# Split-precision F32R Gram products for keys and queries in the gated delta rule, with the operand, norm and ga0 buffers rearranged to fit

A Trainium2 kernel in Tile, reviewed for correctness before it was run.

## The reference

~~~python
import jax, jax.numpy as jnp
from jax import lax
import numpy as np
D_MODEL = 2048
BATCH = 1
SEQ = 256
DEPTH = 1
N_HEADS = 16
HEAD_DIM = 128
D_LIN = N_HEADS * HEAD_DIM
CONV_QKV = 4
CHUNK = 64
POOL_WINDOWS = (2, 4, 8, 16)
N_POOL_GROUPS = len(POOL_WINDOWS)
D_POOL = D_MODEL
POOL_GROUP_DIM = D_POOL // N_POOL_GROUPS
D_FF = 5632
CONV_FFN = 3
EPS = 1e-6
D_IN_PROJ = 4 * D_LIN + 2 * N_HEADS + D_POOL + 2 * D_MODEL
kernel_name = "hybrid_gdn_pool_convglu_trunk"
def rmsnorm(x, w):
    xf = x.astype(jnp.float32)
    y = xf * lax.rsqrt(jnp.mean(xf * xf, axis=-1, keepdims=True) + EPS)
    return (y * w.astype(jnp.float32)).astype(x.dtype)
def l2norm(x):
    xf = x.astype(jnp.float32)
    return xf * lax.rsqrt(jnp.sum(xf * xf, axis=-1, keepdims=True) + EPS)
def causal_dwconv(x, w):
    width = w.shape[0]
    seq = x.shape[1]
    xp = jnp.pad(x, ((0, 0), (width - 1, 0), (0, 0)))
    y = xp[:, 0:seq] * w[0]
    for j in range(1, width):
        y = y + xp[:, j:j + seq] * w[j]
    return y
def gated_delta_rule(q, k, v, g, beta):
    f32 = jnp.float32
    q, k, v, g, beta = (t.astype(f32) for t in (q, k, v, g, beta))
    bsz, seq, nh, dk = q.shape
    dv = v.shape[-1]
    pad = (-seq) % CHUNK
    if pad:
        q, k, v = (jnp.pad(t, ((0, 0), (0, pad), (0, 0), (0, 0))) for t in (q, k, v))
        g, beta = (jnp.pad(t, ((0, 0), (0, pad), (0, 0))) for t in (g, beta))
    n_chunks = (seq + pad) // CHUNK
    def to_chunks(t):
        return t.reshape(bsz, n_chunks, CHUNK, nh, t.shape[-1]).transpose(0, 3, 1, 2, 4)
    q, k, v = to_chunks(q), to_chunks(k), to_chunks(v)
    g = g.reshape(bsz, n_chunks, CHUNK, nh).transpose(0, 3, 1, 2)
    beta = beta.reshape(bsz, n_chunks, CHUNK, nh).transpose(0, 3, 1, 2)
    g = jnp.cumsum(g, axis=-1)
    tril = jnp.tril(jnp.ones((CHUNK, CHUNK), dtype=bool))
    strict = jnp.tril(jnp.ones((CHUNK, CHUNK), dtype=bool), k=-1)
    diff = g[..., :, None] - g[..., None, :]
    decay = jnp.exp(jnp.where(tril, diff, -jnp.inf))
    k_beta = k * beta[..., None]
    v_beta = v * beta[..., None]
    lmat = jnp.where(strict, jnp.einsum('bhnid,bhnjd->bhnij', k_beta, k) * decay, 0.0)
    amat = lmat + jnp.eye(CHUNK, dtype=f32)
    rhs = jnp.concatenate([v_beta, k_beta * jnp.exp(g)[..., None]], axis=-1)
    sol = lax.linalg.triangular_solve(amat, rhs, left_side=True, lower=True, unit_diagonal=True)
    u_val = sol[..., :dv]
    w_cum = sol[..., dv:]
    attn_intra = jnp.einsum('bhnid,bhnjd->bhnij', q, k) * decay
    q_decay = q * jnp.exp(g)[..., None]
    k_to_end = k * jnp.exp(g[..., -1:] - g)[..., None]
    chunk_decay = jnp.exp(g[..., -1])
    xs = tuple(jnp.moveaxis(t, 2, 0) for t in (u_val, w_cum, q_decay, attn_intra, k_to_end, chunk_decay))
    def step(state, inp):
        u_c, w_c, qd_c, at_c, ke_c, dec_c = inp
        v_new = u_c - jnp.einsum('bhcd,bhdv->bhcv', w_c, state)
        o_c = jnp.einsum('bhcd,bhdv->bhcv', qd_c, state) + jnp.einsum('bhij,bhjv->bhiv', at_c, v_new)
        state = state * dec_c[..., None, None] + jnp.einsum('bhcd,bhcv->bhdv', ke_c, v_new)
        return state, o_c
    state0 = jnp.zeros((bsz, nh, dk, dv), dtype=f32)
    _, o = lax.scan(step, state0, xs)
    o = o.transpose(1, 0, 3, 2, 4).reshape(bsz, n_chunks * CHUNK, nh, dv)
    return o[:, :seq]
def causal_multiscale_pool(u):
    seq = u.shape[1]
    uf = u.astype(jnp.float32)
    cs = jnp.pad(jnp.cumsum(uf, axis=1), ((0, 0), (1, 0), (0, 0), (0, 0)))
    t = jnp.arange(seq)
    outs = []
    for gi, win in enumerate(POOL_WINDOWS):
        hi = cs[:, 1:, gi]
        lo = cs[:, jnp.maximum(t + 1 - win, 0), gi]
        cnt = jnp.minimum(t + 1, win).astype(jnp.float32)
        outs.append((hi - lo) / cnt[None, :, None])
    pooled = jnp.stack(outs, axis=2)
    return (pooled - uf).astype(u.dtype)
def setup_inputs(seed: int = 0) -> dict:
    key = jax.random.key(seed)
    ks = jax.random.split(key, 20)
    f32 = jnp.float32
    def nrm(k, shape, scale):
        return jax.random.normal(k, shape, f32) * scale
    def gain(k, shape):
        return 1.0 + 0.02 * jax.random.normal(k, shape, f32)
    x = jax.random.normal(ks[0], (BATCH, SEQ, D_MODEL), f32)
    a_init = jax.random.uniform(ks[4], (DEPTH, N_HEADS), f32, 1.0, 16.0)
    dt = jnp.exp(jax.random.uniform(ks[5], (DEPTH, N_HEADS), f32, np.log(1e-3), np.log(1e-1)))
    dt_bias = dt + jnp.log(-jnp.expm1(-dt))
    return {
        "x": x,
        "norm_mix_w": gain(ks[1], (DEPTH, D_MODEL)),
        "w_in": nrm(ks[2], (DEPTH, D_MODEL, D_IN_PROJ), D_MODEL ** -0.5),
        "conv_qkv_w": nrm(ks[3], (DEPTH, CONV_QKV, 3 * D_LIN), CONV_QKV ** -0.5),
        "a_log": jnp.log(a_init),
        "dt_bias": dt_bias,
        "gdn_norm_w": gain(ks[6], (DEPTH, HEAD_DIM)),
        "pool_w": nrm(ks[7], (DEPTH, N_POOL_GROUPS, POOL_GROUP_DIM, POOL_GROUP_DIM), POOL_GROUP_DIM ** -0.5),
        "pool_scale": gain(ks[8], (DEPTH, D_POOL)),
        "w_out": nrm(ks[9], (DEPTH, D_MODEL, D_MODEL), D_MODEL ** -0.5),
        "norm_ffn_w": gain(ks[10], (DEPTH, D_MODEL)),
        "w_up": nrm(ks[11], (DEPTH, D_MODEL, 2 * D_FF), D_MODEL ** -0.5),
        "conv_ffn_w": nrm(ks[12], (DEPTH, CONV_FFN, D_FF), CONV_FFN ** -0.5),
        "conv_ffn_b": nrm(ks[13], (DEPTH, D_FF), 0.02),
        "w_down": nrm(ks[14], (DEPTH, D_FF, D_MODEL), D_FF ** -0.5),
        "norm_final_w": gain(ks[15], (D_MODEL,)),
    }
def reference(x, norm_mix_w, w_in, conv_qkv_w, a_log, dt_bias, gdn_norm_w, pool_w, pool_scale,
              w_out, norm_ffn_w, w_up, conv_ffn_w, conv_ffn_b, w_down, norm_final_w):
    bsz, seq, _ = x.shape
    splits = np.cumsum([D_LIN, D_LIN, D_LIN, D_LIN, N_HEADS, N_HEADS, D_POOL, D_MODEL]).tolist()
    for l in range(DEPTH):
        h = rmsnorm(x, norm_mix_w[l])
        proj = jnp.einsum('bsd,de->bse', h, w_in[l])
        q, k, v, z, b_raw, a_raw, p_in, g_a, g_b = jnp.split(proj, splits, axis=-1)
        qkv = jax.nn.silu(causal_dwconv(jnp.concatenate([q, k, v], axis=-1), conv_qkv_w[l]))
        q, k, v = jnp.split(qkv, 3, axis=-1)
        q = l2norm(q.reshape(bsz, seq, N_HEADS, HEAD_DIM)) * (HEAD_DIM ** -0.5)
        k = l2norm(k.reshape(bsz, seq, N_HEADS, HEAD_DIM))
        v = v.reshape(bsz, seq, N_HEADS, HEAD_DIM)
        beta = jax.nn.sigmoid(b_raw.astype(jnp.float32))
        g_log = -jnp.exp(a_log[l].astype(jnp.float32)) * jax.nn.softplus(
            a_raw.astype(jnp.float32) + dt_bias[l].astype(jnp.float32))
        o = gated_delta_rule(q, k, v, g_log, beta).astype(x.dtype)
        o = rmsnorm(o, gdn_norm_w[l]) * jax.nn.silu(z.reshape(bsz, seq, N_HEADS, HEAD_DIM))
        y_a = o.reshape(bsz, seq, D_LIN)
        pooled = causal_multiscale_pool(p_in.reshape(bsz, seq, N_POOL_GROUPS, POOL_GROUP_DIM))
        y_b = jnp.einsum('bsgc,gcd->bsgd', pooled, pool_w[l]).reshape(bsz, seq, D_POOL) * pool_scale[l]
        mixed = jax.nn.sigmoid(g_a) * y_a + jax.nn.sigmoid(g_b) * y_b
        x = x + jnp.einsum('bsd,de->bse', mixed, w_out[l])
        h = rmsnorm(x, norm_ffn_w[l])
        gate, up = jnp.split(jnp.einsum('bsd,df->bsf', h, w_up[l]), 2, axis=-1)
        gate = causal_dwconv(gate, conv_ffn_w[l]) + conv_ffn_b[l]
        x = x + jnp.einsum('bsf,fd->bsd', jax.nn.gelu(gate, approximate=False) * up, w_down[l])
    return rmsnorm(x, norm_final_w)
_drawn_inputs = setup_inputs
def setup_inputs(seed=0):
    import zlib
    import numpy as np
    out = dict(_drawn_inputs(seed))
    spreads = {}
    factors = {'norm_mix_w': 3.73,
     'gdn_norm_w': 26.761,
     'pool_scale': 22.147,
     'norm_ffn_w': 15.191,
     'conv_ffn_b': 21.378,
     'norm_final_w': 7.545}
    for name, (base, spread) in spreads.items():
        noise = np.random.default_rng([zlib.crc32(name.encode()), seed]).standard_normal(out[name].shape)
        drawn = base * np.exp(spread * noise) if base else spread * noise
        out[name] = __import__('jax').numpy.asarray(drawn.astype(out[name].dtype))
    for name, factor in factors.items():
        out[name] = (out[name] * factor).astype(out[name].dtype)
    return out
~~~

## The kernel before

This version passed the check below.

Parts that the change does not touch are left out, as marked.

~~~python
from contextlib import ExitStack
from itertools import chain
import concourse.bass as bass
import concourse.tile as tile
from concourse import bass_utils, mybir
from concourse._compat import with_exitstack
F32 = mybir.dt.float32
F32R = mybir.dt.float32r
I32 = mybir.dt.int32
AF = mybir.ActivationFunctionType
ALU = mybir.AluOpType
P = 128
S = 256
D = 2048
NH = 16
KD = D // P
DFF = 5632
KF = DFF // P
EPS = 1e-6
WINDOWS = (2, 4, 8, 16)
PAD = 16
NB = 128 + PAD + 128
C_Q, C_K, C_V, C_Z = 0, 2048, 4096, 6144
C_B, C_P, C_GA, C_GB = 8192, 8224, 10272, 12320
B0 = 32
NR = P // B0
AHEAD = 2
WAIT = 5
LATE = (26, 24, 22, 18)
NEVER = -1e30
# ... lines 31 to 51 left out
):
    nc = tc.nc
    mm = nc.tensor.matmul
    cpool = ctx.enter_context(tc.tile_pool(name="cpool", bufs=1))
    big = ctx.enter_context(tc.tile_pool(name="big", bufs=1))
    wpool = ctx.enter_context(tc.tile_pool(name="wpool", bufs=3))
    dpool = ctx.enter_context(tc.tile_pool(name="dram", bufs=2, space=bass.MemoryType.DRAM))
    psm = ctx.enter_context(tc.tile_pool(name="psm", bufs=4, space=bass.MemoryType.PSUM))
    psg = ctx.enter_context(tc.tile_pool(name="psg", bufs=4, space=bass.MemoryType.PSUM))
# ... lines 61 to 64 left out
    def pg(shape=(P, 512)):
        return psg.tile(list(shape), F32, tag="g", name=nm("psg"))
# ... lines 67 to 69 left out
    UP_PARTS = ("T1", "11", "T2", "21", "T3", "22", "T4")
    KQ_FIRST = ("T1", 5, "11", 6, "T2", 7)
    KQ_MIDDLE = ("21", "T3", "22")
    KQ_THEN = (2, "T4", 3, 4, 5, 6, 7)
# ... lines 74 to 95 left out
    NUP = DFF // 512
    TWO = (1, 2, 3, 4, 5, 6, 7, 9)
# ... lines 98 to 100 left out
    TAIL = 3
# ... lines 102 to 135 left out
    DEEP = ((first_part(1, "T4") + 2, first_part(6, "T3"), "hhi5"),
# ... lines 137 to 163 left out
    SEVEN = ((8, 9, 10, 7), (7, 8, 9, 10))
    PRODUCTS = ("11", "T1", "22", "T3", "T2", "21", "T4")
    DIRECT = [c for c in range(KF // 4) if c not in SEVEN[0]]
    LAST = DIRECT[-2:]
# ... lines 168 to 193 left out
    FIVE, FOUR = (1, 2, 3, 4, 5), (1, 3, 4, 6)
# ... lines 195 to 205 left out
    HALVES = 2
# ... lines 207 to 210 left out
    def load_part(n, k):
        if n == len(loads):
# ... lines 213 to 215 left out
            loads.append(wpool.tile(list(srcs[n].shape), F32, tag="raw", name=nm("raw"), bufs=4))
# ... lines 217 to 219 left out
    UP_BUFFER = {"11": 0, "T1": 1, "T2": 1, "T3": 0, "21": 2, "22": 3, "T4": 1}
    UP_HOMES = ((("xt0", "xt1", "xt2", "xt3"), ("hhi8", "hlo8", "hhi9", "hlo9")),
                (("xt0", "xt2", "xt1", "xt3"), ("hhi6", "hlo6", "hhi7", "hlo7")))
    KQ_HOMES = ("crow", "mv", "pu", "pa")
    def quad_load(c, n):
        ch, i = n // 4, (1, 0, 3, 2)[n % 4]
        if isinstance(c, tuple):
            home = mp.tile([P, 2, 512], F32, tag=KQ_HOMES[i], name=nm("quad"))
        else:
            home = fp.tile([P, 2, 512], F32, tag=UP_HOMES[1 - c % 2][ch][i], name=nm("quad"))
# ... lines 230 to 238 left out
    ORDER = ("11", "12", "22", "21")
# ... lines 240 to 243 left out
    def next_quarter():
        if asked:
            g, i = asked.pop(0)
            half, chunk, what, home = g // 4, SEVEN[g // 4][g % 4], ORDER[i], homes[g][i]
            r = (fp if home[:2] == "xt" else big).tile([P, 2, 512], F32, tag=home, name=nm("quad"))
# ... lines 249 to 261 left out
    def high_half(n, k):
        if k == 0:
            made.append(tuple(wpool.tile([P, 2, 512], F32R, tag=tag, name=nm(tag)) for tag in ("whi", "wlo")))
# ... lines 265 to 275 left out
    def begin(n):
        while len(made) < min(len(srcs), n):
# ... lines 278 to 289 left out
            if fourth and fourth[0] % 4 == 3:
                hi = fp.tile(shape, F32R, tag=fourth[1], name=nm("whi"))
            else:
                fourth = None
                hi = wpool.tile(shape, F32R, tag="whi", name=nm("whi")) if keep is None else \
# ... lines 295 to 303 left out
            else:
                if fourth:
                    lo = fp.tile(shape, F32R, tag="s", name=nm("wlo"))
                else:
                    lo = wpool.tile(shape, F32R, tag="wlo", name=nm("wlo")) if keep is None else \
# ... lines 309 to 329 left out
    def pm1():
        return psm.tile([P, 512], F32, tag="m", name=nm("psm"))
# ... lines 332 to 350 left out
    def pair_product(bank, what, tokens, sums):
# ... lines 352 to 363 left out
        if what == "T1":
            bank["own"] = cpool.tile([P, 512], F32, tag="sqj", name=nm("own"))
# ... lines 366 to 368 left out
        elif what == "T2":
            bank["u"] = mp.tile([P, 512], F32, tag="dec0", name=nm("u"))
            nc.vector.tensor_tensor(bank["u"], a[:, 1], bank["own"], op=ALU.add)
        elif what == "T3":
            nc.vector.tensor_tensor(b[:, 1], a[:, 1], bank["own"], op=ALU.add)
    def high_first(uses, w, first=False):
        for n in range(2):
            for kk in range(2):
# ... lines 377 to 398 left out
    def merged(ps, dst):
        for f in range(4):
            low_half = fp.tile([P, S], F32, tag="lh", bufs=3, name=nm("lh"))
# ... lines 402 to 414 left out
    ones = cpool.tile([P, P], F32, name="ones")
    nc.gpsimd.memset(ones, 1.0)
    ident = cpool.tile([P, P], F32, name="ident")
    nc.gpsimd.affine_select(ident, ones, pattern=[[-1, P]], compare_op=ALU.is_equal, fill=0.0, base=0,
                            channel_multiplier=1)
    epsx = cpool.tile([P, 2], F32, name="epsx")
# ... lines 421 to 426 left out
    def mtile(i, shape, dt, name):
        return big.tile(shape, dt, tag=f"m{i}", name=name)
    mix = tc.tile_pool(name="mix", bufs=1)
    mp = mix.__enter__()
    nmrows = mp.tile([KD, P], F32, tag="w1", name="nmrows")
    rows = nc.scalar.dma_start(nmrows, norm_mix_w[0].rearrange("(r p) -> r p", p=P))
    first = cpool.tile([P, 1], F32, name="first")
# ... lines 434 to 447 left out
    nmw = cpool.tile([P, KD], F32, name="nmw")
    def features(name):
        whole_ = [big.tile([P, 4, 2, S], F32R, tag=f"x{i}", name=f"{name}{i}") for i in (0, 3)]
        first_, last_ = ([w[:, 2 * j : 2 * j + 2] for j in range(2)] for w in whole_)
        between = [big.tile([P, 2, 2, S], F32R, tag=f"x{i}", name=f"{name}{i}") for i in ("1a", "1b", "2a", "2b")]
# ... lines 453 to 471 left out
    ssq4 = cpool.tile([P, 2, 4], F32, tag="ssq4", name="ssq4a")
    def square_x(c):
        for t in range(2):
            junk = cpool.tile([P, 512], F32, tag="sqj", name=nm("junk"))
# ... lines 476 to 526 left out
    NV = 16 + KF
    V_FFN, V_CB = 0, 16
    vrows = mp.tile([NV, P], F32, tag="th", name="vrows")
    cqrows = mp.tile([96, 2, P], F32, tag="cy", bufs=2, name="cqrows")
    cfrows = mp.tile([66, 2, P], F32, tag="cy", bufs=2, name="cfrows")
    alb = cpool.tile([P, NH], F32, name="alb")
    dtb = cpool.tile([P, NH], F32, name="dtb")
    gwb = mp.tile([P, P], F32, name="gwb")
# ... lines 535 to 544 left out
    vec = cpool.tile([P, NV], F32, name="vec")
# ... lines 546 to 548 left out
    cqw = cpool.tile([P, 192], F32, name="cqw")
# ... lines 550 to 553 left out
    cfw = cpool.tile([P, 132], F32, name="cfw")
# ... lines 555 to 558 left out
    def scales(g):
        psb = mp.tile([P, 512], F32, tag="psb", name=nm("psb"))
# ... lines 561 to 564 left out
    def rstd_rows(ssq, dst):
        ms = cpool.tile([P, 2], F32, name=nm("ms"))
        nc.vector.tensor_scalar(ms, ssq, 1.0 / D, EPS, op0=ALU.mult, op1=ALU.add)
        rs = cpool.tile([P, 2], F32, name=nm("rs"))
# ... lines 569 to 572 left out
        for t in range(2):
            dg = cpool.tile([P, P], F32, tag="diag", bufs=2, name=nm("diag"))
# ... lines 575 to 578 left out
    ssq = cpool.tile([P, 2], F32, name="ssq")
    nc.vector.tensor_reduce(ssq, ssq4, axis=mybir.AxisListType.X, op=ALU.add)
    rs1 = rstd_rows(ssq, None)
    rsh = cpool.tile([P, 2], F32, name="rsh")
    nc.vector.tensor_scalar(rsh, rs1, 0.5, None, op0=ALU.mult)
    rsq = cpool.tile([P, 2], F32, name="rsq")
    nc.vector.tensor_scalar(rsq, rs1, 0.25, None, op0=ALU.mult)
    tri = mp.tile([P, P], F32, name="tri")
    nc.gpsimd.affine_select(tri, ones, pattern=[[1, P]], compare_op=ALU.is_ge, fill=0.0, base=0,
                            channel_multiplier=-1)
    low = mp.tile([P, P], F32, name="low")
    nc.gpsimd.affine_select(low, ones, pattern=[[-1, P]], compare_op=ALU.is_gt, fill=0.0, base=0,
                            channel_multiplier=1)
    idb = mp.tile([P, 8, B0], F32, name="idb")
# ... lines 593 to 597 left out
    tio = mp.tile([P, PAD], F32, name="tio")
    nc.gpsimd.iota(tio, pattern=[[1, PAD]], base=1, channel_multiplier=0, allow_small_or_imprecise_dtypes=True)
    icnt = mp.tile([P, 4, PAD], F32, name="icnt")
# ... lines 601 to 603 left out
    idh = mp.tile([P, P], F32, name="idh")
    nc.vector.tensor_scalar(idh, ident, 0.5, None, op0=ALU.mult)
    id2 = mp.tile([64, 32], F32, name="id2")
    nc.vector.tensor_tensor(id2, ident[:64, 0:32], ident[:64, 32:64], op=ALU.add)
    sel = mp.tile([P, 4, 32], F32, name="sel")
# ... lines 609 to 617 left out
    bat = mp.tile([64, 2, S], F32, tag="w2", name="bat")
# ... lines 619 to 623 left out
    bas = mp.tile([P, 2, 32], F32, name="bas")
    for t in range(2):
        nc.vector.tensor_scalar(bas[:, t, :], pbt[:, t, :], rs1[:, t : t + 1], None, op0=ALU.mult)
    beta = mp.tile([P, 2, NH], F32, name="beta")
    nc.scalar.activation(beta, bas[:, :, 0:NH], AF.Tanh, scale=0.5)
    nc.vector.tensor_scalar(beta, beta, 0.5, 0.5, op0=ALU.mult, op1=ALU.add)
    av = mp.tile([P, 2, NH], F32, name="av")
    nc.vector.tensor_tensor(av, bas[:, :, NH : 2 * NH], dtb.unsqueeze(1).to_broadcast([P, 2, NH]), op=ALU.add)
    na = mp.tile([P, 2, NH], F32, name="na")
    nc.vector.tensor_scalar(na, av, -1.0, None, op0=ALU.mult)
    nc.vector.tensor_tensor(na, na, av, op=ALU.min)
    uu = mp.tile([P, 2, NH], F32, name="uu")
    nc.scalar.activation(uu, na, AF.Exp)
    s1 = mp.tile([P, 2, NH], F32, name="s1")
# ... lines 638 to 640 left out
    s2 = mp.tile([P, 2, NH], F32, name="s2")
    nc.vector.tensor_tensor(s2, s1, s1, op=ALU.mult)
    lp = mp.tile([P, 2, NH], F32, name="lp")
# ... lines 644 to 650 left out
    ea = mp.tile([P, NH], F32, name="ea")
    nc.scalar.activation(ea, alb, AF.Exp)
    nc.vector.tensor_scalar(ea, ea, -1.0, None, op0=ALU.mult)
    glog = mp.tile([P, 2, NH], F32, name="glog")
    nc.vector.tensor_tensor(glog, lp, ea.unsqueeze(1).to_broadcast([P, 2, NH]), op=ALU.mult)
    mid = mp.tile([P, P], F32, tag="jk", name="mid")
    nc.vector.tensor_scalar(mid, tri, tri[:, 63:64], None, op0=ALU.subtract)
    crs = mp.tile([NH, 2, P], F32, name="crs")
    crd = dpool.tile([4, 4 * S], F32, tag="crd", bufs=1, name="crd")
    ncum = mp.tile([P, 2, NH], F32, name="ncum")
    tail = mp.tile([P, NH], F32, name="tail")
    head = mp.tile([P, NH], F32, name="head")
    nhead = mp.tile([P, NH], F32, name="nhead")
    def running_sums():
# ... lines 665 to 674 left out
        psd = pg([P, NH])
        mm(psd, low, glog[:, 0, :], start=True, stop=True)
        nc.scalar.activation(tail, psd, AF.Exp)
        psh = pg([P, NH])
# ... lines 679 to 681 left out
    bands = mp.tile([P, NB], F32, name="bands")
    Ta = mp.tile([P, 8, P], F32, name="T")
    TTa = mp.tile([P, 8, P], F32, name="TT")
    def fixed_parts():
        win = WINDOWS[3]
        nc.gpsimd.memset(bands, 0.5 / win)
        nc.vector.tensor_scalar(bands[:, 0:PAD], icnt[:, 3, :], 0.5, None, op0=ALU.mult)
        for cs in (slice(0, P + PAD), slice(P + PAD, NB)):
            b = bands[:, cs]
            n = cs.stop - cs.start
            nc.gpsimd.affine_select(b, b, pattern=[[1, n]], compare_op=ALU.is_ge, fill=0.0, base=0,
                                    channel_multiplier=-1)
            nc.gpsimd.affine_select(b, b, pattern=[[-1, n]], compare_op=ALU.is_ge, fill=0.0, base=win - 1,
                                    channel_multiplier=1)
            nc.vector.tensor_tensor(b[:, 0:P], b[:, 0:P], idh, op=ALU.subtract)
        nc.gpsimd.memset(Ta, 0.0)
        nc.gpsimd.memset(TTa, 0.0)
    half = mp.tile([P, 2, 1], F32, name="half")
# ... lines 700 to 702 left out
    SH = 3
    vrow = dpool.tile([4, SH + S, 512], F32, tag="vrow", bufs=1, name="vrow")
    zr = mp.tile([P, 2, 512], F32, tag="mv", name="zr")
# ... lines 706 to 709 left out
    def evict(ps, by=None):
        by = rs1 if by is None else by
        e = mp.tile([P, 2, 512], F32, tag="ev", bufs=1, name=nm("ev"))
# ... lines 713 to 715 left out
    def v_taps(g):
        taps = []
        for n, tag in enumerate(("sz", "yb")):
            tp = mp.tile([P, 2, 512], F32, tag=tag, name=nm("taps"))
            for i in range(2):
                with tc.issue_after(last_load[0]):
                    nc.sync.dma_start(tp[:, i, :], conv_qkv_w[0, 2 * n + i, C_V + 512 * g : C_V + 512 * g + 512]
                                      .partition_broadcast(P))
                taps.append(tp[:, i, :].unsqueeze(1).to_broadcast([P, 2, 512]))
# ... lines 725 to 728 left out
    def v_moved(e, g, vt):
# ... lines 730 to 732 left out
        for j in (1, 2, 3):
            m = mp.tile([P, 2, 512], F32, name=nm("mv"), **(dict(tag="cy", bufs=2) if j < 3 else dict(tag="mv")))
            nc.sync.dma_start(m, vrow[g, SH - j : SH - j + S, :].rearrange("(t p) d -> p t d", p=P))
            moved_of[g].append(m)
    def v_conv(g, vt):
# ... lines 738 to 743 left out
        th = mp.tile([P, 2, 512], F32, tag="th", name=nm("th"))
        nc.scalar.activation(th, vt, AF.Tanh)
        yield
        nc.vector.scalar_tensor_tensor(vt, th, 1.0, vt, op0=ALU.add, op1=ALU.mult)
        yield
    def conv_silu(e, kind, g, dst):
        pts = turned(e)
        y = mp.tile([P, 4, S], F32, tag="cy", bufs=2, name=nm("cy"))
        for f in range(4):
            r = kind * 16 + 4 * g + f
            gs = pts[f // 2][:, f % 2, :]
            def w(j):
# ... lines 756 to 763 left out
        th = mp.tile([P, 4, S], F32, tag="th", name=nm("th"))
        nc.scalar.activation(th, y, AF.Tanh)
        yield
        k_conv.append(nc.vector.scalar_tensor_tensor(dst, th, 1.0, y, op0=ALU.add, op1=ALU.mult).ins)
    k_conv = []
    convs = []
    def along(steps, pieces):
        next(pieces, None)
        for _ in steps:
            yield
            next(pieces, None)
    ending = []
    def gdn(g, kq, vt, conv, res):
        ga0 = mp.tile([P, 4, 512], F32, tag="ga0", name=nm("ga0"))
        ga1 = mp.tile([P, 4, 256], F32, tag="ga1", name=nm("ga1"))
        ssk = mp.tile([P, 2, 4], F32, tag="ssk", name=nm("ssk"))
        nk = mp.tile([P, 2, 4], F32, tag="nk", name=nm("nk"))
        sj = mp.tile([P, 2, 4], F32, tag="sj", name=nm("sj"))
        st = mp.tile([P, 4], F32, tag="st", name=nm("st"))
        dec0 = mp.tile([P, 4, P], F32, tag="dec0", name=nm("dec0"))
        dec1 = mp.tile([P, 4, P], F32, tag="dec1", name=nm("dec1"))
        crow = mp.tile([P, 4, 2, P], F32, tag="crow", name=nm("crow"))
        with tc.issue_after(last_load[0]):
            nc.sync.dma_start(crow.rearrange("p h t i -> p (h t i)"), crd[g].partition_broadcast(P))
        yield
        def later_rows(hp):
            d = crow[:, 2 * hp : 2 * hp + 2].rearrange("p h t i -> p (h t) i")
            nc.gpsimd.affine_select(d, d, pattern=[[0, 4], [1, P]], compare_op=ALU.is_ge, fill=NEVER, base=0,
                                    channel_multiplier=-1)
        later_rows(0)
        yield
        for hp in range(2):
            for h in (2 * hp, 2 * hp + 1):
                for t, dec in ((0, dec0), (1, dec1)):
                    nc.scalar.activation(dec[:, h, :], crow[:, h, t, :], AF.Exp,
                                         bias=ncum[:, t, 4 * g + h : 4 * g + h + 1])
            if hp == 0:
                later_rows(1)
            yield
        for hp in range(2):
            h0 = 2 * hp
            hs = slice(h0, h0 + 2)
            grams = []
            for h in (h0, h0 + 1):
                pg0 = pg()
                mm(pg0, kq[:, h, 0, 0:P], kq[:, h, :, :], start=True, stop=True)
                pg1 = pg([P, 2, P])
                mm(pg1, kq[:, h, 0, P:S], kq[:, h, :, P:S], start=True, stop=True)
                jk = mp.tile([P, P], F32, tag="jk", name=nm("jk"))
                for t, src in ((0, pg0[:, 0:P]), (1, pg1[:, 0, :])):
                    nc.vector.tensor_tensor_reduce(jk, src, ident, scale=1.0, scalar=0.0, op0=ALU.mult,
                                                   op1=ALU.add, accum_out=ssk[:, t, h : h + 1])
                grams.append((pg0, pg1))
                yield
            nc.vector.tensor_scalar(ssk[:, :, hs], ssk[:, :, hs], EPS, None, op0=ALU.add)
            nc.gpsimd.tensor_tensor(nk[:, :, hs], ssk[:, :, hs], half.to_broadcast([P, 2, 2]), op=ALU.pow)
            nc.vector.reciprocal(sj[:, :, hs], ssk[:, :, hs])
            nc.vector.tensor_tensor(sj[:, :, hs], sj[:, :, hs], beta[:, :, 4 * g + h0 : 4 * g + h0 + 2], op=ALU.mult)
            nc.vector.tensor_tensor(st[:, hs], sj[:, 0, hs], tail[:, 4 * g + h0 : 4 * g + h0 + 2], op=ALU.mult)
            for h in (h0, h0 + 1):
                pg0, pg1 = grams[h - h0]
                own, next_half = slice(0, P), slice(P, S)
                ga0h = ga0[:, h, :].rearrange("p (a s) -> p a s", a=2)
                pg0h = pg0.rearrange("p (a s) -> p a s", a=2)
                nc.vector.scalar_tensor_tensor(ga0h[:, :, own], pg0h[:, :, own], sj[:, 0, h : h + 1],
                                               dec0[:, h, :].unsqueeze(1).to_broadcast([P, 2, P]),
                                               op0=ALU.mult, op1=ALU.mult)
                nc.scalar.activation(ga0h[:, :, next_half], pg0h[:, :, next_half], AF.Copy, scale=st[:, h : h + 1])
                nc.vector.scalar_tensor_tensor(ga1[:, h, :].rearrange("p (a s) -> p a s", a=2),
                                               pg1, sj[:, 1, h : h + 1],
                                               dec1[:, h, :].unsqueeze(1).to_broadcast([P, 2, P]),
                                               op0=ALU.mult, op1=ALU.mult)
                yield
        def lt(h, t):
            return ga0[:, h, 0:P] if t == 0 else ga1[:, h, 0:P]
        cdd = dpool.tile([8, P, B0], F32, tag="cdd", name=nm("cdd"))
        for r in range(NR):
            rs = slice(B0 * r, B0 * (r + 1))
            for t, gt in ((0, ga0), (1, ga1)):
                nc.sync.dma_start(cdd[4 * t : 4 * t + 4, rs, :].rearrange("q p i -> p q i"), gt[rs, :, rs])
        lb = mp.tile([P, B0, B0], F32, tag="dec0", name=nm("lb"))
        for cq in range(4):
            nc.sync.dma_start(lb[32 * cq : 32 * cq + 32], cdd.rearrange("q (r j) i -> (q r) j i", j=B0))
        yield
        q2 = kq[:, :, 1, :]
        nc.scalar.activation(q2, q2, AF.Square)
        yield
        qx = kq[:, :, 0, :]
        nc.vector.transpose(qx, q2)
        yield
        qp = mp.tile([P, 32], F32, tag="qp", name=nm("qp"))
        nc.vector.tensor_reduce(qp.rearrange("p (h c) -> p h c", h=4), qx.rearrange("p h (c j) -> p h c j", j=32), axis=mybir.AxisListType.X,
                                op=ALU.add)
        yield
        for _ in range(WAIT - 3 + LATE[g]):
            yield
        tb = mp.tile([P, 8, B0], F32, tag="tb", name=nm("tb"))
        tmp = mp.tile([P, 8, B0], F32, tag="tmp", name=nm("tmp"))
        with tc.issue_after(last_split[0]):
            nc.vector.tensor_copy(tb, idb)
        for j in range(B0 - 1):
            n = j // 4 + 1
            tv = tmp[:, :n, j + 1 :]
            nc.vector.tensor_tensor(tv, lb[:, j, j + 1 :].unsqueeze(1).to_broadcast([P, n, B0 - 1 - j]),
                                    tb[:, :n, j : j + 1].to_broadcast([P, n, B0 - 1 - j]), op=ALU.mult)
            nc.vector.tensor_tensor(tb[:, :n, j + 1 :], tb[:, :n, j + 1 :], tv, op=ALU.subtract)
            if j % 3 == 2:
                yield
        tbd = dpool.tile([32, 8, 4, B0], F32, tag="tbd", name=nm("tbd"))
        for cq in range(4):
            nc.sync.dma_start(tbd[:, :, cq, :], tb[32 * cq : 32 * cq + 32])
        for r in range(NR):
            rs = slice(B0 * r, B0 * (r + 1))
            nc.sync.dma_start(TTa[rs, :, rs], tbd.rearrange("(q r) m a i -> r (m a) q i", q=8)[r])
        yield
        for _ in conv:
# ... lines 880 to 885 left out
        for r in range(NR):
            rs = slice(B0 * r, B0 * (r + 1))
            nc.vector.transpose(Ta[rs, :, rs], TTa[rs, :, rs])
        yield
        while g == 3 and not ending:
            yield
        if g == 3:
# ... lines 893 to 898 left out
        T = [Ta.rearrange("p (t h) c -> p t h c", t=2)[:, :, 2 * hp : 2 * hp + 2] for hp in range(2)]
        TT = [TTa.rearrange("p (t h) c -> p t h c", t=2)[:, :, 2 * hp : 2 * hp + 2] for hp in range(2)]
        pairs = [(slice(o, o + 32), slice(o + 32, o + 64)) for o in (0, 64)]
        U = []
        for hp in range(2):
            pu = pg([P, 2, 2, 32])
            for t, i in probs:
                for lo, up in pairs:
                    mm(pu[up, t, i, :], lt(2 * hp + i, t)[lo, up], T[hp][lo, t, i, lo], start=True, stop=True)
            u = mp.tile([P, 2, 2, 32], F32, tag="U", bufs=2, name=nm("U"))
            for lo, up in pairs:
                nc.scalar.copy(u[up], pu[up])
            U.append(u)
        pn = pg([P, 4, 2, 4])
        mm(pn.rearrange("p h t c -> p (h t c)"), sel.rearrange("p b i -> p (b i)"), qp, start=True, stop=True)
        ro = mp.tile([P, 2, 4], F32, tag="ro", name=nm("ro"))
        for c in range(4):
            pr = slice(32 * c, 32 * c + 32)
            nc.vector.tensor_scalar(ro[pr], pn[pr, :, :, c].rearrange("p h t -> p t h"), EPS * P, EPS * EPS * P,
                                    op0=ALU.mult, op1=ALU.add)
        yield from step(3)
        for hp in range(2):
            px = pg([P, 2, 2, 32])
            for t, i in probs:
                for lo, up in pairs:
                    mm(px[up, t, i, :], TT[hp][up, t, i, up], U[hp][up, t, i, :], start=True, stop=True)
            for lo, up in pairs:
                nc.vector.tensor_scalar(T[hp][up, :, :, lo], px[up], -1.0, None, op0=ALU.mult)
                nc.vector.transpose(TT[hp][lo, :, :, up], T[hp][up, :, :, lo])
        yield from step(3)
        lo, up = slice(0, 64), slice(64, 128)
        U = []
        for hp in range(2):
            pu = pg([P, 2, 2, 64])
            for t, i in probs:
                mm(pu[up, t, i, :], lt(2 * hp + i, t)[lo, up], T[hp][lo, t, i, lo], start=True, stop=True)
            u = mp.tile([P, 2, 2, 64], F32, tag="U", bufs=2, name=nm("U"))
            nc.scalar.copy(u[up], pu[up])
            U.append(u)
        yield from step(2)
        for hp in range(2):
            px = pg([P, 2, 2, 64])
            for t, i in probs:
                mm(px[lo, t, i, :], U[hp][up, t, i, :], TT[hp][up, t, i, up], start=True, stop=True)
            nc.vector.tensor_scalar(TT[hp][lo, :, :, up], px[lo], -1.0, None, op0=ALU.mult)
        yield from step(2)
        w1 = mp.tile([P, 4, P], F32, tag="w1", name=nm("w1"))
        w2 = mp.tile([P, 4, P], F32, tag="w2", name=nm("w2"))
        pw = pg([P, 4, P])
        for h in range(4):
            mm(pw[:, h, :], TT[h // 2][:, 0, h % 2, :], vt[:, 0, h, :], start=True, stop=True)
        nc.scalar.copy(w1, pw)
        yield from step(2)
        pr = pg([P, 4, P])
        for h in range(4):
            mm(pr[:, h, :], ga0[:, h, P : 2 * P], w1[:, h, :], start=True, stop=True)
        for h in range(4):
            nc.vector.scalar_tensor_tensor(vt[:, 1, h, :], pr[:, h, :], nhead[:, 4 * g + h : 4 * g + h + 1],
                                           vt[:, 1, h, :], op0=ALU.mult, op1=ALU.add)
        yield from step(2)
        pa = pg([P, 4, P])
        for h in range(4):
            mm(pa[:, h, :], ga0[:, h, 384:512], w1[:, h, :], start=True, stop=True)
        for h in range(4):
            nc.scalar.activation(vt[:, 0, h, :], pa[:, h, :], AF.Copy, scale=head[:, 4 * g + h : 4 * g + h + 1])
        pw = pg([P, 4, P])
        for h in range(4):
            mm(pw[:, h, :], TT[h // 2][:, 1, h % 2, :], vt[:, 1, h, :], start=True, stop=True)
        nc.scalar.copy(w2, pw)
        yield from step(2)
        po = [pg([P, 4, P]) for t in range(2)]
        for h in range(4):
            mm(po[0][:, h, :], ga0[:, h, 256:384], w1[:, h, :], start=True, stop=True)
        for h in range(4):
            mm(po[1][:, h, :], ga1[:, h, P : 2 * P], w2[:, h, :], start=True, stop=True)
        nc.vector.tensor_tensor(vt[:, 1], vt[:, 0], po[1], op=ALU.add)
        po = [po[0], vt[:, 1]]
        yield from step(2)
        so = mp.tile([P, 2, 4], F32, tag="so", name=nm("so"))
        for t in range(2):
            o2 = mp.tile([P, 4, P], F32, tag="dec1", name=nm("o2"))
            nc.scalar.activation(o2, po[t], AF.Square, scale=float(P) ** -0.5)
            nc.vector.tensor_reduce(so[:, t, :], o2, axis=mybir.AxisListType.X, op=ALU.add)
        yield
# ... lines 983 to 986 left out
        yield
        res.append((po, ro, vt))
    def by_halves(h):
        return [h[:, 2 * j : 2 * j + 2, t * P : (t + 1) * P] for t in range(2) for j in range(2)]
    def sums_into(s, a11, a12, a21, a22):
        s1, s2, s3, s4 = (s[:, n].rearrange("p (k s) -> p k s", k=2) for n in range(4))
        nc.vector.tensor_tensor(s1, a21, a22, op=ALU.add)
        nc.vector.tensor_tensor(s2, s1, a11, op=ALU.subtract)
        nc.vector.tensor_tensor(s3, a11, a21, op=ALU.subtract)
        nc.vector.tensor_tensor(s4, a12, s2, op=ALU.subtract)
    xsums = []
    def x_sums():
        h = mp.tile([P, 4, S], F32, tag="mv", name=nm("whole"))
# ... lines 1000 to 1002 left out
        s = mp.tile([P, 4, S], F32, tag="pu", name=nm("sums"))
        sums_into(s, *by_halves(h))
        hi, lo = (mtile(i, [P, 4, S], F32R, nm("xs")) for i in (3, 7))
        nc.scalar.copy(hi, s)
        nc.vector.tensor_tensor(lo, s, hi.bitcast(F32), op=ALU.subtract)
        xsums.extend((hi, lo))
    pair_bank = {}
# ... lines 1010 to 1014 left out
            else:
                gemm_a(xh, xl, KD, (step,), ps, flush)
    for g in range(4):
        kq = mp.tile([P, 4, 2, S], F32, tag="kq", bufs=1, name=nm("kq"))
        for kind, dst in ((1, kq[:, :, 0, :]), (0, kq[:, :, 1, :])):
            if g == 0:
                ps = ps_k0 if kind else gemm_a(xh, xl, KD)
            elif kind:
                ps = pair_bank["ps"][0]
                kq_steps(KQ_THEN, ps)
            else:
                ps = gemm_a(xh, xl, KD, range(2, 8), pair_bank["ps"][1], 3)
            e = evict(ps)
            convs.append(conv_silu(e, kind, g, dst))
            if g:
                later.append(lambda conv=convs[-1]: sum(1 for _ in conv))
                later.extend(mixing)
                mixing.clear()
            elif kind:
                later.append(lambda conv=convs[-1]: side_work.__setitem__(0, chain(conv, running_sums())))
            else:
                later.append(drain)
        vt = mp.tile([P, 2, 4, P], F32, tag="vt", name=nm("vt"))
        vt2 = vt.rearrange("p t h d -> p t (h d)")
        res = []
        later.append(lambda g=g, kq=kq, vt=vt, res=res, conv=convs[-1]: side_work.__setitem__(
            0, along(gdn(g, kq, vt, v_conv(g, vt), res), conv)))
        v_taps(g)
        if g == 0:
            later.append(x_sums)
            def after_k(k_conv=k_conv[0]):
                with tc.issue_after(last_pow[0]), tc.issue_after(k_conv):
                    fixed_parts()
            later.append(after_k)
        e = evict(gemm_a(xh, xl, KD), rsh)
        nc.sync.dma_start(vrow[g, SH : SH + S, :].rearrange("(t p) d -> p t d", p=P), e)
        later.append(lambda e=e, g=g, vt2=vt2: v_moved(e, g, vt2))
        win = WINDOWS[g]
# ... lines 1053 to 1057 left out
        def banded(e=e, g=g, phi=phi, plo=plo):
            plo.append(mtile(4 + g, [P, 4, S], F32R, nm("plo")))
            for f2 in range(2):
                pt = pg([P, 2, S])
                for ff in range(2):
                    fs = slice((2 * f2 + ff) * P, (2 * f2 + ff + 1) * P)
                    mm(pt[:, ff, P:S], e[:, 1, fs], bands[:, P + PAD : NB], start=True, stop=False,
                       skip_group_check=True)
                    mm(pt[:, ff, 0 : P + PAD], e[:, 0, fs], bands[:, 0 : P + PAD], start=False, stop=True,
                       skip_group_check=True)
                fs = slice(2 * f2, 2 * f2 + 2)
                nc.scalar.copy(phi[:, fs, :], pt)
                nc.vector.tensor_tensor(plo[0][:, fs, :], pt, phi[:, fs, :].bitcast(F32), op=ALU.subtract)
        def pooled(e=e, g=g, win=win, phi=phi, plo=plo):
            u = mp.tile([P, 4, S], F32, tag="pu", name=nm("pu"))
            for f2, pt in enumerate(turned(e)):
                nc.scalar.copy(u[:, 2 * f2 : 2 * f2 + 2, :], pt)
            src, n = u, 1
            while n < win:
                if n * 4 == win:
                    dst = mp.tile([P, 4, S], F32, tag="pa", name=nm("pa"))
                else:
                    dst = mtile(4 + g, [P, 4, S], F32, nm("pb"))
                nc.scalar.copy(dst[:, :, 0:n], src[:, :, 0:n])
                nc.vector.tensor_tensor(dst[:, :, n:], src[:, :, n:], src[:, :, : S - n], op=ALU.add)
                src, n = dst, 2 * n
            pool = mp.tile([P, 4, S], F32, tag="pa", name=nm("pool"))
            nc.vector.tensor_tensor(pool[:, :, 0:win], src[:, :, 0:win],
                                    icnt[:, g, 0:win].unsqueeze(1).to_broadcast([P, 4, win]), op=ALU.mult)
            nc.vector.tensor_tensor(pool[:, :, 0:win], pool[:, :, 0:win], u[:, :, 0:win], op=ALU.subtract)
            nc.vector.scalar_tensor_tensor(pool[:, :, win:], src[:, :, win:], 1.0 / win, u[:, :, win:],
                                           op0=ALU.mult, op1=ALU.subtract)
            nc.scalar.copy(phi, pool)
            plo.append(mtile(4 + g, [P, 4, S], F32R, nm("plo")))
            nc.vector.tensor_tensor(plo[0], pool, phi.bitcast(F32), op=ALU.subtract)
        later.append(banded if g == 3 else pooled)
        def gate(ps, tag):
            th = mp.tile([P, 2, 512], F32, tag=tag, name=nm("gate"))
            for t in range(2):
                nc.scalar.activation(th[:, t, :], ps[:, t, :], AF.Tanh, scale=rsh[:, t : t + 1])
            return th
        tb = gate(gemm_a(xh, xl, KD), "th")
        yb = mp.tile([P, 2, 512], F32, tag="yb", name=nm("yb"))
        nc.vector.scalar_tensor_tensor(yb, tb, 1.0, psb.unsqueeze(1).to_broadcast([P, 2, 512]),
                                       op0=ALU.add, op1=ALU.mult)
        sz = None
        for part in ("pool", "z") if g == 3 else ("z", "pool"):
# ... lines 1105 to 1109 left out
            else:
                ps = gemm_a(xh, xl, KD)
                sz = mp.tile([P, 2, 512], F32, tag="sz", name=nm("sz"))
                th = gate(ps, "th")
                for t in range(2):
                    nc.vector.scalar_tensor_tensor(sz[:, t], th[:, t], 1.0, ps[:, t], op0=ALU.add, op1=ALU.mult)
# ... lines 1116 to 1176 left out
    fp = ctx.enter_context(tc.tile_pool(name="ffn", bufs=1))
    xts = [fp.tile([P, 2, 512], F32, tag=f"xt{c}", name=f"xt{c}") for c in range(4)]
    xt_d = dpool.tile([P, 2, D], F32, tag="xtd", bufs=1, name="xtd")
# ... lines 1180 to 1185 left out
    ssq4 = cpool.tile([P, 2, 4], F32, tag="ssq4", name="ssq4b")
    for c in range(4):
# ... lines 1188 to 1198 left out
        for t in range(2):
            jk = cpool.tile([P, 512], F32, tag="sqj", name=nm("sqj"))
# ... lines 1201 to 1221 left out
    ssq2 = cpool.tile([P, 2], F32, name="ssq2")
# ... lines 1223 to 1228 left out
    def four_sums(a11, a12, a21, a22, hi, lo):
        s = fp.tile([P, 4, S], F32, tag="s", name=nm("sums"))
# ... lines 1231 to 1234 left out
    y_d = {c: dpool.tile([P, 4, S], F32, tag=f"y{c}", bufs=1, name=f"y{c}") for c in (7, 8, 9)}
    def bring(c):
        if c != 10:
            whole[c] = fp.tile([P, 4, S], F32, tag={8: "hlo10", 9: "eu", 7: "y"}[c], name=nm("whole"))
            nc.gpsimd.dma_start(whole[c], y_d[c])
    def half_sums(c):
        if c == 10:
            h = whole[c]
            hi, lo = (fp.tile([P, 4, S], F32R, tag=tag, name=nm("sh")) for tag in ("eg", "eu"))
        else:
            h = whole[c]
            b = fp.tile([P, 2, 4, S], F32R, tag="ups", name="sx") if c == 8 else \
                big.tile([P, 2, 4, S], F32R, tag="x3" if c == 9 else "x0", name="sx")
            hi, lo = b[:, 0], b[:, 1]
        sums_of[c] = four_sums(*by_halves(h), hi, lo)
    def up_sums(ch):
        h = fp.tile([P, 4, S], F32, tag="y", name=nm("whole"))
# ... lines 1252 to 1255 left out
        if ch:
            b = [fp.tile([P, 4, S], F32R, tag=tag, name=nm("ups")) for tag in ("hhi10", "hlo10")]
        else:
            ups_ = fp.tile([P, 2, 4, S], F32R, tag="ups", name="ups")
            b = [ups_[:, 0], ups_[:, 1]]
        return four_sums(*by_halves(h), *b)
    def gate_part(c, pts):
        y = fp.tile([P, 4, S], F32, tag="y", name=nm("y"))
# ... lines 1264 to 1282 left out
    def up_part(c, pts):
# ... lines 1284 to 1292 left out
        else:
            hh = fp.tile([P, 4, S], F32R, tag=f"hhi{c}", name=f"hhi{c}")
            hl = fp.tile([P, 4, S], F32R, tag=f"hlo{c}", name=f"hlo{c}")
# ... lines 1296 to 1298 left out
        hlo.append(hl)
    def products(ps, high, low, w, first, last, cs=slice(0, 512), shared=False):
        for kk in range(2):
            for n, (part_, lhs) in enumerate(((w[0], high), (w[0], low), (w[1], high))):
# ... lines 1303 to 1308 left out
    def up_product(c, what, ch):
# ... lines 1310 to 1331 left out
        elif what == "T1":
            own = cpool.tile([P, 512], F32, tag="sqj", name=nm("own"))
# ... lines 1334 to 1341 left out
    def up_plain(c, col, kp):
# ... lines 1343 to 1348 left out
        if kp == KD // 2 - 1:
            e = fp.tile([P, 2, 512], F32, tag=("eg", "eu")[col], name=nm("e"))
# ... lines 1351 to 1417 left out
    ssq5 = cpool.tile([P, 2, 5], F32, name="ssq5")
    part = cpool.tile([P, 2], F32, name="part")
    rs = cpool.tile([P, 2], F32, name="rsf")
    def block(t, c, cs=slice(0, 512)):
        return xts[c][:, t, cs]
    def plus(t, c, src, cs=slice(0, 512)):
        xs = block(t, c, cs)
        nc.vector.scalar_tensor_tensor(xs, src, rs2[:, t : t + 1], xs, op0=ALU.mult, op1=ALU.add)
    def squared(t, c, n):
        jk = cpool.tile([P, 512], F32, tag="sqj", name=nm("sqj"))
# ... lines 1428 to 1432 left out
    OPERAND = {"11": (0, 0), "21": (1, 0), "22": 3, "T1": 0, "T3": 2, "T2": 1, "T4": (1, 1)}
    wk = []
    for hf in range(2):
# ... lines 1436 to 1446 left out
        for n, step in enumerate(steps[hf]):
# ... lines 1448 to 1466 left out
            if hf and what == "22" and chunk == SEVEN[hf][1]:
                nfin.append(big.tile([P, D], F32, tag="x0", name="nfin"))
# ... lines 1469 to 1471 left out
            if what == "11" and chunk == (SEVEN[0][1], SEVEN[1][3])[hf]:
                late_ = fp.tile([P, 2, 2, 512], F32, tag="ups", name="xtl") if hf else None
                for c in range(2):
                    xts[2 * hf + c] = late_[:, c] if hf else fp.tile([P, 2, 512], F32, tag=f"xt{c}", name=f"xt{c}")
# ... lines 1476 to 1492 left out
            if chunk == SEVEN[hf][-1] and what == PRODUCTS[-1]:
                c0, c1 = 2 * hf, 2 * hf + 1
                u = fp.tile([P, 2, 512], F32, tag="y" if hf else "s", name=nm("u"))
# ... lines 1496 to 1523 left out
    for t in range(2):
# ... lines 1525 to 1548 left out
        else:
# ... lines 1550 to 1555 left out
            jk = cpool.tile([P, 512], F32, tag="sqj", name=nm("sqj"))
# ... lines 1557 to 1563 left out
        jk = cpool.tile([P, 512], F32, tag="sqj", name=nm("sqj"))
# ... lines 1565 to 1571 left out
_INS = ["x", "norm_mix_w", "w_in", "conv_qkv_w", "a_log", "dt_bias", "gdn_norm_w", "pool_w", "pool_scale",
        "w_out", "norm_ffn_w", "w_up", "conv_ffn_w", "conv_ffn_b", "w_down", "norm_final_w"]
_OUTS = [((1, 256, 2048), "float32")]
def kernel(**inputs):
# ... lines 1576 to 1582 left out
    for name in _INS:
# ... lines 1584 to 1587 left out
        args.append(nc.dram_tensor(f"in_{name}_dram", a.shape, _mybir.dt.from_np(a.dtype), kind="ExternalInput").ap())
    for i, (shape, dtype) in enumerate(_OUTS):
        dt = _mybir.dt.from_np(_np.dtype(dtype))
        args.append(nc.dram_tensor(f"out_{i}_dram", shape, dt, kind="ExternalOutput").ap())
# ... lines 1592 to 1597 left out
~~~

## The change

The key/key and key/query Gram products are moved from plain F32 matmuls to three F32R matmuls each (high·high, high·low, low·high), the scheme the large projections already use. The convolution now writes an F32R high part and its F32R residual. The residuals borrow the space of ga0, which is cut into one tile per head pair so each half can be taken over once its Grams are done. The query norms are taken from the convolution's own F32 tile, with the squaring and the transpose moved up beside the Grams.

~~~diff
--- before.py
+++ after.py
@@ -763,19 +763,31 @@
                 yield
         th = mp.tile([P, 4, S], F32, tag="th", name=nm("th"))
         nc.scalar.activation(th, y, AF.Tanh)
         yield
-        k_conv.append(nc.vector.scalar_tensor_tensor(dst, th, 1.0, y, op0=ALU.add, op1=ALU.mult).ins)
+        k_conv.append(nc.vector.scalar_tensor_tensor(y, th, 1.0, y, op0=ALU.add, op1=ALU.mult).ins)
+        high, low = dst
+        for hp in range(2):
+            hs = slice(2 * hp, 2 * hp + 2)
+            nc.scalar.copy(high[:, hs, 1 - kind, :], y[:, hs])
+            nc.vector.tensor_tensor(low[hp][:, :, 1 - kind, :], y[:, hs], high[:, hs, 1 - kind, :].bitcast(F32),
+                                    op=ALU.subtract)
+            if hp == 0 and kind == 0:
+                yield
+        if kind == 0:
+            q_rows[g] = y
     k_conv = []
     convs = []
+    q_rows = {}
     def along(steps, pieces):
         next(pieces, None)
         for _ in steps:
             yield
             next(pieces, None)
     ending = []
     def gdn(g, kq, vt, conv, res):
-        ga0 = mp.tile([P, 4, 512], F32, tag="ga0", name=nm("ga0"))
+        high, low = kq
+        ga0 = [None, None]
         ga1 = mp.tile([P, 4, 256], F32, tag="ga1", name=nm("ga1"))
         ssk = mp.tile([P, 2, 4], F32, tag="ssk", name=nm("ssk"))
         nk = mp.tile([P, 2, 4], F32, tag="nk", name=nm("nk"))
         sj = mp.tile([P, 2, 4], F32, tag="sj", name=nm("sj"))
@@ -799,32 +811,44 @@
                                          bias=ncum[:, t, 4 * g + h : 4 * g + h + 1])
             if hp == 0:
                 later_rows(1)
             yield
+        yield
         for hp in range(2):
             h0 = 2 * hp
             hs = slice(h0, h0 + 2)
             grams = []
             for h in (h0, h0 + 1):
                 pg0 = pg()
-                mm(pg0, kq[:, h, 0, 0:P], kq[:, h, :, :], start=True, stop=True)
                 pg1 = pg([P, 2, P])
-                mm(pg1, kq[:, h, 0, P:S], kq[:, h, :, P:S], start=True, stop=True)
+                lowh = low[hp][:, h - h0]
+                for ps_, rows in ((pg0, slice(0, S)), (pg1, slice(P, S))):
+                    keys = slice(rows.start, rows.start + P)
+                    mm(ps_, high[:, h, 0, keys], high[:, h, :, rows], start=True, stop=False)
+                    mm(ps_, high[:, h, 0, keys], lowh[:, :, rows], start=False, stop=False)
+                    mm(ps_, lowh[:, 0, keys], high[:, h, :, rows], start=False, stop=True)
                 jk = mp.tile([P, P], F32, tag="jk", name=nm("jk"))
                 for t, src in ((0, pg0[:, 0:P]), (1, pg1[:, 0, :])):
                     nc.vector.tensor_tensor_reduce(jk, src, ident, scale=1.0, scalar=0.0, op0=ALU.mult,
                                                    op1=ALU.add, accum_out=ssk[:, t, h : h + 1])
                 grams.append((pg0, pg1))
+                if h == 1:
+                    q2 = q_rows[g]
+                    nc.scalar.activation(q2, q2, AF.Square)
+                if h == 2:
+                    qx = mp.tile([P, 4, S], F32, tag="th", name=nm("qx"))
+                    nc.vector.transpose(qx, q2)
                 yield
             nc.vector.tensor_scalar(ssk[:, :, hs], ssk[:, :, hs], EPS, None, op0=ALU.add)
             nc.gpsimd.tensor_tensor(nk[:, :, hs], ssk[:, :, hs], half.to_broadcast([P, 2, 2]), op=ALU.pow)
             nc.vector.reciprocal(sj[:, :, hs], ssk[:, :, hs])
             nc.vector.tensor_tensor(sj[:, :, hs], sj[:, :, hs], beta[:, :, 4 * g + h0 : 4 * g + h0 + 2], op=ALU.mult)
             nc.vector.tensor_tensor(st[:, hs], sj[:, 0, hs], tail[:, 4 * g + h0 : 4 * g + h0 + 2], op=ALU.mult)
+            ga0[hp] = mp.tile([P, 2, 512], F32, tag=f"ga0{hp}", name=nm("ga0"))
             for h in (h0, h0 + 1):
                 pg0, pg1 = grams[h - h0]
                 own, next_half = slice(0, P), slice(P, S)
-                ga0h = ga0[:, h, :].rearrange("p (a s) -> p a s", a=2)
+                ga0h = ga0[hp][:, h - h0, :].rearrange("p (a s) -> p a s", a=2)
                 pg0h = pg0.rearrange("p (a s) -> p a s", a=2)
                 nc.vector.scalar_tensor_tensor(ga0h[:, :, own], pg0h[:, :, own], sj[:, 0, h : h + 1],
                                                dec0[:, h, :].unsqueeze(1).to_broadcast([P, 2, P]),
                                                op0=ALU.mult, op1=ALU.mult)
@@ -834,23 +858,18 @@
                                                dec1[:, h, :].unsqueeze(1).to_broadcast([P, 2, P]),
                                                op0=ALU.mult, op1=ALU.mult)
                 yield
         def lt(h, t):
-            return ga0[:, h, 0:P] if t == 0 else ga1[:, h, 0:P]
+            return ga0[h // 2][:, h % 2, 0:P] if t == 0 else ga1[:, h, 0:P]
         cdd = dpool.tile([8, P, B0], F32, tag="cdd", name=nm("cdd"))
         for r in range(NR):
             rs = slice(B0 * r, B0 * (r + 1))
-            for t, gt in ((0, ga0), (1, ga1)):
-                nc.sync.dma_start(cdd[4 * t : 4 * t + 4, rs, :].rearrange("q p i -> p q i"), gt[rs, :, rs])
+            for q, n, gt in ((0, 2, ga0[0]), (2, 2, ga0[1]), (4, 4, ga1)):
+                nc.sync.dma_start(cdd[q : q + n, rs, :].rearrange("q p i -> p q i"), gt[rs, :, rs])
         lb = mp.tile([P, B0, B0], F32, tag="dec0", name=nm("lb"))
         for cq in range(4):
             nc.sync.dma_start(lb[32 * cq : 32 * cq + 32], cdd.rearrange("q (r j) i -> (q r) j i", j=B0))
         yield
-        q2 = kq[:, :, 1, :]
-        nc.scalar.activation(q2, q2, AF.Square)
-        yield
-        qx = kq[:, :, 0, :]
-        nc.vector.transpose(qx, q2)
         yield
         qp = mp.tile([P, 32], F32, tag="qp", name=nm("qp"))
         nc.vector.tensor_reduce(qp.rearrange("p (h c) -> p h c", h=4), qx.rearrange("p h (c j) -> p h c j", j=32), axis=mybir.AxisListType.X,
                                 op=ALU.add)
@@ -950,16 +969,16 @@
         nc.scalar.copy(w1, pw)
         yield from step(2)
         pr = pg([P, 4, P])
         for h in range(4):
-            mm(pr[:, h, :], ga0[:, h, P : 2 * P], w1[:, h, :], start=True, stop=True)
+            mm(pr[:, h, :], ga0[h // 2][:, h % 2, P : 2 * P], w1[:, h, :], start=True, stop=True)
         for h in range(4):
             nc.vector.scalar_tensor_tensor(vt[:, 1, h, :], pr[:, h, :], nhead[:, 4 * g + h : 4 * g + h + 1],
                                            vt[:, 1, h, :], op0=ALU.mult, op1=ALU.add)
         yield from step(2)
         pa = pg([P, 4, P])
         for h in range(4):
-            mm(pa[:, h, :], ga0[:, h, 384:512], w1[:, h, :], start=True, stop=True)
+            mm(pa[:, h, :], ga0[h // 2][:, h % 2, 384:512], w1[:, h, :], start=True, stop=True)
         for h in range(4):
             nc.scalar.activation(vt[:, 0, h, :], pa[:, h, :], AF.Copy, scale=head[:, 4 * g + h : 4 * g + h + 1])
         pw = pg([P, 4, P])
         for h in range(4):
@@ -967,9 +986,9 @@
         nc.scalar.copy(w2, pw)
         yield from step(2)
         po = [pg([P, 4, P]) for t in range(2)]
         for h in range(4):
-            mm(po[0][:, h, :], ga0[:, h, 256:384], w1[:, h, :], start=True, stop=True)
+            mm(po[0][:, h, :], ga0[h // 2][:, h % 2, 256:384], w1[:, h, :], start=True, stop=True)
         for h in range(4):
             mm(po[1][:, h, :], ga1[:, h, P : 2 * P], w2[:, h, :], start=True, stop=True)
         nc.vector.tensor_tensor(vt[:, 1], vt[:, 0], po[1], op=ALU.add)
         po = [po[0], vt[:, 1]]
@@ -1014,10 +1033,11 @@
                 pair_product(pair_bank, step, (xh, xl), xsums)
             else:
                 gemm_a(xh, xl, KD, (step,), ps, flush)
     for g in range(4):
-        kq = mp.tile([P, 4, 2, S], F32, tag="kq", bufs=1, name=nm("kq"))
-        for kind, dst in ((1, kq[:, :, 0, :]), (0, kq[:, :, 1, :])):
+        kq = (mp.tile([P, 4, 2, S], F32R, tag="kq", bufs=1, name=nm("khi")),
+              [mp.tile([P, 2, 2, S], F32R, tag=f"ga0{hp}", name=nm("klo")) for hp in range(2)])
+        for kind, dst in ((1, kq), (0, kq)):
             if g == 0:
                 ps = ps_k0 if kind else gemm_a(xh, xl, KD)
             elif kind:
                 ps = pair_bank["ps"][0]
~~~

## The check

The check is the build for the chip, then a run in the instruction-level simulator with its race detector on. The run must end, and the outputs must be finite and agree with the reference within bounds. The ways it can end:

A. it passes
B. a data race: two accesses to the same memory (SBUF, PSUM or DRAM) that nothing orders, a PSUM bank conflict among them
C. a semaphore race: a wait that different increments can meet, or an increment or clear that is not ordered with a wait and can change what the wait sees
D. deadlock or hang: instructions wait on each other for ever, whether the build finds the cycle, the simulator stops, or the run times out
E. NaN or inf turns up in an output or on the way
F. wrong values: finite, but they differ from the reference by more than the check allows
G. a read of memory that was never written or still holds another tile's data, or an access out of bounds
H. the build refuses the kernel: no space, an operand or instruction that the hardware rules do not allow, or a check of the builder such as low-precision accumulation
I. the chip stops the program with an error

## The review, before the run

**Program order of group 0's query convolution (highest risk).** For g = 0 this convolution is interleaved with `gdn` by `along`.
- Before, `gdn` yielded four times ahead of the first Gram, so five `next(pieces)` calls preceded it. That version passed, so the convolution had at most five segments, whatever the hidden tap loop does.
- Now `if hp == 0 and kind == 0: yield` makes at most six. The bare `yield` after the decay loop gives 1 + 5 = 6 calls.
- All high/low writes and `q_rows[g] = y` are therefore coded before `high[:, h, 0, keys]` is read. This is exact but sufficient.
- For g ≥ 1, `sum(1 for _ in conv)` exhausts the convolution before `gdn` is installed.
- The key convolution gains no yield, so `k_conv[0]` exists as early as before.

**Slots `ga00`/`ga01`, one buffer each.** The code order is klo(g), ga0(g), klo(g+1).
- klo[hp] is last read by the Grams of its two heads. `ga0[hp] = mp.tile(...)` is first written after both, and those writes need the Gram banks anyway.
- klo(g+1) must wait for the `po[0]` matmuls late in `gdn(g)`. That tail needs U, w1, w2, vt, dec1 and PSUM. The next convolution's `turned` banks are released by the taps into y, not by the residual write, so no cycle appears.
- Each tag is 4 KiB per partition for either tile (2·512·4 and 2·2·256·4). The total equals the old 8 KiB ga0, and `kq` is unchanged, so space is unchanged.

**Slots `cy`, two buffers.** The query y now lives until `nc.vector.transpose(qx, q2)`.
- `v_moved`'s second `cy` tile may have to wait for that transpose. The transpose needs only y and the `th` slot.
- A cycle would follow if the z gate's `th = gate(ps, "th")` were coded before qx: qx waits for that th, th for sz, sz for the taps in `v_conv`, those for the moved tile, and that for y.
- qx is written in `gdn`'s tenth segment, which starts within the v projection. The gate comes only after the p and gate projections, so qx should be first.
- The per-part stepping is hidden, so this place deserves the least trust.

**Slot `th`.** qx is released by the `qp` reduce six yields later. That reduce depends on nothing that a later `th` user produces. qx is [P, 4, S], the size of the largest other tiles there, and is fully written before its read.

**Step count up to qp.** One yield is added before the Grams and one removed before `qp`, so the `qp` reduce stays in segment 16. The `LATE` spacing, `lb` and the solve keep their places.

**PSUM.** Each bank has one group: start on the first matmul, stop on the third, with pg0's three finished before pg1's begin. The Trainium skill's PSUM page says a starting matmul clears the bits of its whole bank in the quadrants it writes; no other group is open there. Four banks per head pair, as before.

**Shapes and indices.**
- `1 - kind` puts k at 0 and q at 1, as before.
- pg0 has keys 0:128 and N = 2·256 = 512. pg1 has keys 128:256 and N = 2·128.
- `lt` and the three recurrent products use `[h // 2][:, h % 2]`.
- The cdd copies cover q 0–1, 2–3 and 4–7, the same `4t + h` layout.
- ga0 is fully written: own and next half, for both a.

**Dtypes.** High comes from `nc.scalar.copy` into F32R and low from a subtract against `bitcast(F32)`, both idioms already present (phi/plo). F32 and F32R tiles already share tags elsewhere, as in pb and plo.

**In-place updates.** y is squared only after the copies and residuals read it, and Tile orders the write after them.

**Numerics.** Only low·low is dropped, the same loss the projections accept. Norms come from the same Gram diagonal for keys and from full F32 y for queries.

A 0.84, B 0.01, C 0.01, D 0.05, E 0.01, F 0.03, G 0.02, H 0.03, I 0.00

Forecast: A.

## The result

The version passed the check. It also gave the right result on a Trainium2 chip.

## Which parts matter

Each of these was run through the same check:

- the change without its part at lines 961 to 1019 (from `mm(pa[:, h, :], ga0[:, h, 384:512], w1[:, h, :], start=True, stop=True`) of the kernel before: was refused by the build ("ValueError: too many values to unpack (expected 2) /   line 1040, in kernel_body: ps = ps_k0 if kind else gemm_a(xh, xl, KD) /   line 349, in gemm_a: side()")

## Why

The version passed, so every order below held. Why each holds is read from the code, except where a run is named.

**Query convolution against the first Gram, group 0.** These two are interleaved by `along`, so a read coded too early would find unwritten bytes.
- Before the change, `gdn` yielded four times ahead of the first Gram, so `next(pieces, None)` ran five times. That version passed, so its convolution had at most five segments.
- The new `if hp == 0 and kind == 0: yield` makes at most six, and the bare `yield` after the decay loop makes six calls.
- There is slack besides. The last segment holds only the second head pair's writes and `q_rows[g] = y`. The second head pair is first read four segments after the first Gram, and `q_rows[g]` one segment after it.
- By this count the bare `yield` could even go (not run). If further yields put the first pair's residual in a seventh segment, it would be coded after the Gram that reads it (not run).

**`ga00` and `ga01`, one buffer each.** In code order klo[hp] is written, then read by the Grams of its two heads. Then `ga0[hp]` is first written, by products that read those Gram banks. So `ga0[hp]` waits only for work coded earlier.

The split by head pair is what makes this possible. Suppose one tile for all four heads shared the slot.
- The waiter, the first `ga0` write for head 0, stands earlier in the code than the Grams of heads 2 and 3.
- Those Grams would be the last readers of the residuals, so that write would wait for them.
- They need `psg` banks, of which there are four (`bufs=4`). All four are held by the Grams of heads 0 and 1, and released only by the `ga0` and `ga1` products.
- The `ga1` products do not wait for the slot and could free two banks, but head 2's Grams would take both. Head 2's `ga1` product needs `sj`, computed for heads 2 and 3 together, so head 3's Grams would find no bank. That is a cycle (not run).

**Next group's residual against this group's `ga0`.** klo(g+1) takes the slot once the last reader, the `po[0]` matmuls, is done. Those depend on nothing that klo(g+1) produces. Where the end of `gdn` falls against the next convolution is decided in lines left out; the pass shows that their order suffices.

**`cy` and `th`.** The query y keeps its `cy` slot until `nc.vector.transpose(qx, q2)`, and qx keeps `th` until the `qp` reduce. By count the transpose is now in `gdn`'s tenth segment (it was in the fifteenth), and the reduce is in the sixteenth, as before the change. The stepping of side work inside the projections is left out, so the passing run, not the printed code, settles that no later `th` user comes between with a cycle.

**In-place square.** `nc.scalar.activation(q2, q2, AF.Square)` overwrites y, while the Grams read `high` and `low`. Both were taken from y earlier in the code, and Tile orders the write after those reads. Squaring `high` in place instead would have fed squares to the later Grams (not run).

**PSUM.** Each bank holds one group of three matmuls: start on the first, stop on the third. pg0's group closes before pg1's opens, in another bank.

**Numbers.** Only low·low is dropped. high plus low rebuilds y, up to whatever F32R loses of the residual, because the subtract uses `high[...].bitcast(F32)`.

**The run with a part left out.** Without the part at lines 961 to 1019 the build stopped with "too many values to unpack (expected 2)", called from `side()` inside `gemm_a` at `ps = ps_k0 if kind else gemm_a(xh, xl, KD)`. At that call `gdn` is not yet installed. This points to `high, low = dst` in the key convolution, given a single tile instead of a pair; the failing line itself is not printed. The run shows that the pair is needed by the new code. It settles nothing about slots, order or precision.

## On a chip

A simulator pass leaves open whether F32R products round on the chip as they are modelled; nothing shown states that precision. The reported run on a Trainium2 chip gave the right result, so any difference in rounding did no harm to this kernel there; the gain in time is not shown.

## The review in hindsight

The forecast was right. The deciding step was the count of `next(pieces)` calls: five before, at most five segments because the earlier version passed, then six against at most six. The other was the lifetime order klo, ga0, klo(g+1) for each head pair.

There are two small flaws. "This is exact but sufficient" understates the margin: the sixth segment writes only the second head pair and `q_rows[g]`, neither of which the first Gram reads, so all six calls are not needed before it.

"The `LATE` spacing, `lb` and the solve keep their places" is not quite true. Counting yields, the `cdd` and `lb` copies move from the thirteenth segment to the fourteenth, with an empty fifteenth after them. The `qp` reduce and what follows keep theirs. Tile orders the copies by their data, and the pass shows that the move did no harm.

The review also found the ga0 order safe without saying why the tile had to be cut in two. The four `psg` banks, all held by one head pair, are the reason.

Naming the stepping of `th` and `cy` as least certain was fair, since those lines are left out.

## What to carry to other kernels

When generators are interleaved and one gains a yield, count the steps of both up to the first read, and note which bytes each step really writes; a version that passed gives a bound on the hidden steps. When a buffer is lent to another tile by sharing a tag, check that the new owner's first write waits only for readers coded before it, and count the PSUM banks those readers need. If a later reader needs a bank that the waiting write must release, cut the tile at the boundary where the banks turn over.
